# A change to a kernel

A Trainium2 kernel in raw Bass. Each change is traced through the code before it is run; then its result is given, and at the end why.

## The inputs

From the reference program:

~~~python
D_MODEL = 1024
BATCH = 1
SEQ = 512
DEPTH = 1
GRID_W = 64
CTX_LEN = 256
D_HYENA = 512
HYENA_ORDER = 2
FILTER_EMB = 33
FILTER_WIDTH = 64
FILTER_TARGET = 1e-2
FAST_DECAY_PCT = 0.3
SLOW_DECAY_PCT = 1.5
N_HEADS = 4
HEAD_DIM = 64
D_ATTN = N_HEADS * 2 * HEAD_DIM
ROPE_BASE = 10000.0
Q_BLOCK = 128
D_FF = ((8 * D_MODEL + 3 * 256 - 1) // (3 * 256)) * 256
EPS = 1e-6
OFF_Q = (HYENA_ORDER + 1) * D_HYENA
OFF_K = OFF_Q + D_ATTN
OFF_V = OFF_K + D_ATTN
OFF_G = OFF_V + D_ATTN
N_COLS = OFF_G + 2 * D_MODEL
DEPTH_2 = 2
N_MIXERS = 2
CHUNK = 128
GMLP_WIDTH = 2 * D_MODEL
GMLP_GROUPS = 8
GMLP_GROUP_DIM = GMLP_WIDTH // GMLP_GROUPS
FOX_HEAD_DIM = 64
FOX_HEADS = D_MODEL // FOX_HEAD_DIM
FOX_WIDTH = FOX_HEADS * FOX_HEAD_DIM
D_FF_2 = 4 * D_MODEL
N_GMLP = (DEPTH_2 + 1) // 2
N_FOX = DEPTH_2 // 2
RMS_EPS = 1e-6
LN_EPS = 1e-5
_drawn_inputs = setup_inputs
def setup_inputs(seed=0):
    out = dict(first_inputs(seed))
    for name, value in second_inputs(seed + 1).items():
        if name != "x":
            out[name + "_2"] = value
    return out
def setup_inputs(seed=0):
    import zlib
    import numpy as np
    out = dict(_drawn_inputs(seed))
    spreads = {}
    factors = {'g_mix_post': 2.955,
     'g_ffn_post': 3.081,
     'hy_conv_b': 8.0,
     'hy_f_b1': 3.416,
     'hy_f_b2': 2.826,
     'hy_f_freq': 8.0,
     'lambda_q1': 8.0,
     'lambda_k1': 8.0,
     'lambda_q2': 3.493,
     'att_subln_g': 4.174,
     'gmlp_ln_g_2': 7.426,
     'gmlp_ln_b_2': 7.322,
     'fox_q_g_2': 8.0,
     'fox_k_g_2': 8.0,
     'mix_norm_g_2': 3.221}
    for name, (base, spread) in spreads.items():
        noise = np.random.default_rng([zlib.crc32(name.encode()), seed]).standard_normal(out[name].shape)
        drawn = base * np.exp(spread * noise) if base else spread * noise
        out[name] = __import__('jax').numpy.asarray(drawn.astype(out[name].dtype))
    for name, factor in factors.items():
        out[name] = (out[name] * factor).astype(out[name].dtype)
    return out
~~~

## The kernel

This version passes the check below. Parts that the changes do not touch are left out, as marked.

~~~python
import math
from contextlib import ExitStack
import concourse.bass as bass
from concourse import mybir
F32 = mybir.dt.float32
F32R = mybir.dt.float32r
ALU = mybir.AluOpType
ACT = mybir.ActivationFunctionType
AX = mybir.AxisListType
P = 128
D = 1024
KD = D // P
L = 512
NT = L // P
# ... lines 15 to 17 left out
HEADS = 4
HY = 512
HC = HY // P
FF = 2816
FC = FF // P
# ... lines 23 to 26 left out
RING = 4
# ... lines 28 to 34 left out
TB, CB = {}, {}
_t, _c = 0, RING
for _n, _nt, _nc in PHASES:
    TB[_n], CB[_n] = _t, _c
# ... lines 39 to 42 left out
for _n, _w in [("g_mix_pre", 8), ("g_mix_post", 8), ("g_ffn_pre", 8), ("g_ffn_post", 8), ("b_ada", 48),
               ("conv_w", 36), ("conv_b", 12), ("subln", 1), ("ln_g", 16), ("ln_b", 16),
               ("mixn", 16), ("mlpn", 16), ("q_g", 1), ("k_g", 1), ("b_f", 1),
# ... lines 46 to 51 stand in the diff
    with ctx:
        def sb(name, shape, dt=F32):
            return ctx.enter_context(nc.sbuf_tensor(name, shape, dt))
        def sem(name):
            return ctx.enter_context(nc.semaphore(name))
        def overlay(start, specs):
            with ExitStack() as s:
                if start:
                    s.enter_context(nc.sbuf_tensor(f"gap_{specs[0][0]}", [P, start // 4], F32))
                return [s.enter_context(nc.sbuf_tensor(n, sh, dt)) for n, sh, dt in specs]
        KB = 1024
        raw = [sb(f"w_raw{i}", [P, 8, P]) for i in range(RING)]
        whi = [sb(f"w_hi{i}", [P, 8, P], F32R) for i in range(RING)]
        wlo = [sb(f"w_lo{i}", [P, 8, P], F32R) for i in range(RING)]
        xT = sb("xT", [P, KD, L])
# ... lines 67 to 69 left out
        ones_d = sb("ones_d", [P, P])
# ... lines 71 to 75 left out
        acol = sb("acol", [P, 64])
        small = sb("small", [P, 96])
        zcol = sb("zcol", [P, 1])
        epsc = sb("epsc", [P, 2])
        work = sb("work", [P, 4, L])
# ... lines 81 to 86 stand in the diff
        BIG = 32 * KB
        hh, hl = overlay(HB, [("h_hi", [P, KD, L], F32R), ("h_lo", [P, KD, L], F32R)])
        fE, fO = overlay(HB, [("filt_e", [P, NT, 2 * HY], F32), ("filt_o", [P, NT, 2 * HY], F32)])
        (ff_out,) = overlay(HB, [("ff_out", [P, KD, L], F32)])
        (ghi,) = overlay(HB, [("gate_hi", [P, 16, L], F32R)])
        Gr0, Gs0, Gr1, Gs1 = overlay(BIG, [(n, [P, NT, HY], F32) for n in ("gr0", "gs0", "gr1", "gs1")])
        Gr, Gs = [Gr0, Gr1], [Gs0, Gs1]
        C0, S0, dec, fw3, zT, fw1, fw2, hd, targ, tn, fab = overlay(BIG + 32 * KB, [
            ("c_int", [P, NT, HY], F32), ("s_int", [P, NT, HY], F32), ("decay", [P, 5, HY], F32),
# ... lines 96 to 101 stand in the diff
            ("pad0", [P, L + 2], F32), ("pad1", [P, L + 2], F32)])
        pads = [pad0, pad1]
        (pw,) = overlay(BIG + 72 * KB, [("pointwise", [P, 2, 4, L], F32)])
        zhi, zlo, ohi, olo = overlay(BIG, [("z_hi", [P, HC, L], F32R), ("z_lo", [P, HC, L], F32R),
                                           ("o_hi", [P, HC, L], F32R), ("o_lo", [P, HC, L], F32R)])
# ... lines 107 to 114 left out
        (mo,) = overlay(BIG, [("mix_out", [P, KD, L], F32)])
# ... lines 116 to 130 left out
        acc, aux = bank[0:4], bank[4:8]
# ... lines 132 to 134 left out
        w_landed = [sem(f"w_landed{i}") for i in range(RING)]
        w_hi, w_lo, w_used, ada_used, c_free = (sem(n) for n in ("w_hi", "w_lo", "w_used", "ada_used", "c_free"))
        d_cols, d_filt, d_dft, d_att, d_x, d_ws, d_wf, d_c, d_out, d_filt2 = (sem(n) for n in (
            "d_cols", "d_filt", "d_dft", "d_att", "d_x", "d_ws", "d_wf", "d_c", "d_out", "d_filt2"))
        d_cvec = sem("d_cvec")
        consts, c_silu, ada_ready, lam_prod, lam_mm, lam_exp, lam_ready = (sem(n) for n in (
            "consts", "c_silu", "ada_ready", "lam_prod", "lam_mm", "lam_exp", "lam_ready"))
        f_mm, f_arg, f_sin, f_ab, f_eo, g_mm, g_used, f_dve, f_dec = (sem(n) for n in (
# ... lines 143 to 149 stand in the diff
        v_step = sem("v_step")
        x_sg, x_g1, x_gl, x_ln, log_done = (sem(n) for n in ("x_sg", "x_g1", "x_gl", "x_ln", "log_done"))
        d_crow = [sem(f"d_crow{i}") for i in range(2)]
        kv_ev, q_rot, q_done, v_tr, v_nat = (sem(n) for n in (
            "kv_ev", "q_rot", "q_done", "v_tr", "v_nat"))
        a_s, a_mx, a_p, a_cm, a_tr, a_ev, a_o, a_sq, a_ss, a_std, a_tmp, a_hi, a_lo, a_ch = (sem(n) for n in (
            "a_s", "a_mx", "a_p", "a_cm", "a_tr", "a_ev", "a_o", "a_sq", "a_ss", "a_std", "a_tmp", "a_hi", "a_lo", "a_ch"))
        m_sg, m_t, m_sum, m_hi, m_lo = (sem(n) for n in ("m_sg", "m_t", "m_sum", "m_hi", "m_lo"))
        o_ev = sem("o_ev")
        s_silu, s_prod, s_hi, s_lo, f_ev = (sem(n) for n in ("s_silu", "s_prod", "s_hi", "s_lo", "f_ev"))
        gl, gmean, gxc, gsq, gss, gstd, grs, gvt, gv, gtr, gvn, gsp, gta, gtm, ghis, glos, gws = (sem(n) for n in (
            "g_gelu", "g_mean_mm", "g_xc", "g_sq", "g_ss", "g_std", "g_rs", "g_vt", "g_vdone", "g_tr", "g_vn",
            "g_sp", "g_ta", "g_tm", "g_his", "g_los", "g_ws"))
        gmd = sem("g_mean_done")
        m_r, m_rsq, m_rhi, m_rlo, m_dn = (sem(n) for n in ("m_relu", "m_rsq", "m_rhi", "m_rlo", "m_dn"))
        x_fl, x_lf, x_c, x_ini = (sem(n) for n in ("x_fl", "x_lf", "x_c", "x_ini"))
        x_lfv = sem("x_lfv")
        x_sq, x_ss, x_std, x_qk, x_vt, x_vtr, x_vn, x_gt, x_s, x_mk, x_mx, x_p, x_rc, x_rd, x_pn, x_pt, x_pe, x_o, x_og, x_hi, x_lo = (
            sem(n) for n in ("x_sq", "x_ss", "x_std", "x_qk", "x_vt", "x_vtr", "x_vn", "x_gt", "x_s", "x_mk",
# ... lines 169 to 188 left out
        def fox_steps(engine, step):
            step(0, None, None, 0)
            step(1, 0, None, 1)
            with engine.Fori(0, 3) as j:
                step(j * 2 + 2, j * 2 + 1, j * 2, 0)
                step(j * 2 + 3, j * 2 + 2, j * 2 + 1, 1)
            step(None, 7, 6, 0)
            step(None, None, 7, 1)
# ... lines 197 to 205 stand in the diff
            sp.dma_start(cols[:], a["cols"]).then_inc(d_cols, 16)
            sp.dma_start(cvec, a["cvec"]).then_inc(d_cvec, 16)
# ... lines 208 to 224 left out
            with sp.Fori(1, TILES // RING) as i:
                for s in range(RING):
                    sp.wait_ge(w_lo, i * RING + (s - RING + 1))
                    sp.dma_start(raw[s][:], a["w"][bass.ds(i * RING + (s + ADA_T), 1)].rearrange("o p k n -> p (o k) n")).then_inc(w_landed[s], 16)
        @block.gpsimd
        def _(g):
# ... lines 231 to 235 left out
            g.memset(epsc[:, 1:2], LN_EPS)
            g.memset(blk64[:], 0.0).then_inc(consts, 1)
# ... lines 238 to 243 stand in the diff
                    g.tensor_tensor(wlo[s][:], raw[s][:], whi[s][:].bitcast(F32), ALU.subtract).then_inc(w_lo, 1)
            g.wait_ge(d_ws, 32)
            g.affine_select(out=wsT[:], in_=wsT[:], compare_op=ALU.is_ge, fill=0.0, base=0,
                            pattern=[[0, 8], [1, P]], channel_multiplier=-1).then_inc(gws, 1)
            with g.Fori(TB["g_in"] // RING, TILES // RING) as i:
                for s in range(RING):
                    g.wait_ge(w_hi, i * RING + (s + 1))
                    g.tensor_tensor(wlo[s][:], raw[s][:], whi[s][:].bitcast(F32), ALU.subtract).then_inc(w_lo, 1)
        @block.scalar
        def _(act):
            A = nc.scalar.activation
            act.dma_start(xT[:], a["xT"]).then_inc(d_x, 16)
            act.dma_start(ident[:], a["ident"]).then_inc(d_x, 16)
            act.dma_start(rot[:], a["rot"]).then_inc(d_x, 16)
            act.dma_start(cmask[:], a["cmask"]).then_inc(d_x, 16)
            def one(ap):
                return ap.rearrange("p (o n) -> p o n", o=1)
            def hi_split(v, s, first=False):
                act.wait_ge(w_landed[s], v * 4 + (16 * (ADA_T // RING) + 16 - 4 * s))
                if not first:
                    act.wait_ge(w_used, v - (RING - 1))
                A(whi[s][:], raw[s][:], ACT.Copy).then_inc(w_hi, 1)
            roots = [0]
            def inverse_root(out, mean_square, done, eps=0, scale=1.0, W=L):
                A(std[:, 0:W], mean_square, ACT.Ln, bias=epsc[:, eps:eps + 1], scale=scale).then_inc(log_done, 1)
                roots[0] += 1
                act.wait_ge(log_done, roots[0])
                A(out, std[:, 0:W], ACT.Exp, scale=-0.5).then_inc(done, 1)
# ... lines 272 to 281 stand in the diff
                for k in range(KD):
                    act.wait_ge(nm_tmp, n * KD + k + 1)
                    A(hi_[:, k, :], tmp[k % 2][:, 0:W], ACT.Identity, bias=sh(k)).then_inc(h_hi, 1)
# ... lines 285 to 289 left out
                A(hd[0:64, :], tn[:], ACT.Sin).then_inc(f_sin, 1)
# ... lines 291 to 296 stand in the diff
                A(Gr[o][:, f, :], aux[2 * (q % 2)][:], ACT.Copy, scale=1.0 / HY)
                A(Gs[o][:, f, :], aux[2 * (q % 2) + 1][:], ACT.Copy, scale=1.0 / HY).then_inc(g_used, 1)
# ... lines 299 to 305 stand in the diff
            for u in range(12):
# ... lines 307 to 310 left out
                act.wait_ge(w_used, u + 1)
# ... lines 312 to 315 left out
                A(pads[u % 2][:, 1:L + 1], acc[u % 4][:], ACT.Copy).then_inc(c_free, 1)
            for c in range(8):
                act.wait_ge(hy_tr, c + 1)
                dst = n0 if c < 4 else n1
                A(dst[:, :, (c % 4) * P:(c % 4 + 1) * P], aux[c % 2][:].rearrange("p (t n) -> p t n", t=NT), ACT.Copy).then_inc(hy_nat, 1)
            for c in range(HC):
                act.wait_ge(hy_z, c + 1)
                A(zhi[:, c, :], tmp[c % 2][:], ACT.Copy).then_inc(hy_zhi, 1)
            act.wait_ge(hy_zlo, HC)
# ... lines 325 to 332 stand in the diff
                A(vN[:, h, 4:6, :], aux[3][:, 0:CTX].rearrange("p (t n) -> p t n", t=2), ACT.Copy).then_inc(v_nat, 1)
            for u in range(12):
                t = TB["qkv"] + u
                hi_split(t + 2, (t + 2) % RING)
                act.wait_ge(w_used, t + 1)
                if 2 <= u < 10:
                    act.wait_ge(q_done, u - 1)
# ... lines 340 to 345 stand in the diff
                    v_natural(u - 9)
            v_natural(3)
            for n in range(ATT_STEPS + 4):
                if n < ATT_STEPS:
                    if n > 1:
                        act.wait_ge(a_tr, n - 1)
                    for m in range(2):
                        b = att_col(n, m)
                        act.wait_ge(a_mx, 2 * n + m + 1)
                        A(pp[:, n % 2, m, :], scores[m][:, 0:NKEY], ACT.Exp, bias=small[:, b:b + 1], scale=0.125,
                          accum_out=small[:, b + 1:b + 2]).then_inc(a_p, 1)
# ... lines 357 to 363 left out
                if n > NT:
                    h = (n - 2) // NT - 1
                    if n % NT == 2:
                        act.wait_ge(a_o, h + 1)
                        A(sq[0][:], aux[2][:], ACT.Square).then_inc(a_sq, 1)
# ... lines 369 to 371 left out
                    if n % NT == 0 and h >= 0:
                        act.wait_ge(a_tmp, h + 1)
                        A(ohi[:, h, :], tmp[0][:], ACT.Copy).then_inc(a_hi, 1)
            act.wait_ge(a_tmp, HEADS)
            A(ohi[:, HEADS - 1, :], tmp[0][:], ACT.Copy).then_inc(a_hi, 1)
# ... lines 377 to 462 left out
            def mlp(layer, last):
# ... lines 464 to 490 left out
            def fox_act(g, a_, b_, par):
# ... lines 492 to 500 left out
                for n in range(8):
# ... lines 502 to 514 left out
                    if a_ is not None:
                        e, qi = n // 4, n % 4
                        W = (qi + 1) * P
# ... lines 518 to 541 left out
                if g is not None:
                    act.wait_ge(w_used, v0 + 4)
# ... lines 544 to 552 left out
            for k in range(KD):
                act.wait_ge(c_free, CB["dn1b"] + k + 1)
                act.dma_start(a["out"][:, k, :], xT[:, k, :]).then_inc(d_out, 16)
            act.wait_ge(d_out, 16 * KD)
        @block.tensor
        def _(pe):
            mm = nc.tensor.matmul
            def tile(v, s, bank_, xh, xl, blocks=8, start=True, stop=True, last=True, first_block=0, free=None):
                pe.wait_ge(w_lo, v + 1)
                if free is not None:
                    pe.wait_ge(c_free, free)
                for k in range(blocks):
                    b = first_block + k
                    m1 = mm(bank_, whi[s][:, b, :], xh[k], start=start and k == 0, stop=False)
                    mm(bank_, whi[s][:, b, :], xl[k], start=False, stop=False)
                    m1 = mm(bank_, wlo[s][:, b, :], xh[k], start=False, stop=stop and k == blocks - 1)
                if last:
                    m1.then_inc(w_used, 1)
# ... lines 571 to 581 stand in the diff
            pe.wait_ge(consts, 2)
            pe.wait_ge(lam_prod, 1)
            mm(acc[1][:, 0:2], ones[0:64, :], small[0:64, 4:6], start=True, stop=True).then_inc(lam_mm, 1)
            pe.wait_ge(f_sin, 1)
# ... lines 586 to 591 stand in the diff
                    pe.wait_ge(f_dec, p - 1)
                for d in range(2):
                    m1 = mm(aux[2 * (p % 2) + d][:], hd[0:65, t * P:(t + 1) * P], fw3[:, (2 * o + d) * HY:(2 * o + d + 1) * HY],
# ... lines 595 to 597 left out
            for q in range(8):
# ... lines 599 to 601 left out
                for r, (mat, src) in enumerate(((C0, fE), (S0, fO))):
                    for t in range(NT):
                        m1 = mm(aux[2 * (q % 2) + r][:], mat[:, t, f * P:(f + 1) * P], src[:, t, o * HY:(o + 1) * HY],
# ... lines 605 to 614 stand in the diff
                pe.wait_ge(hy_conv, c + 1)
                if c >= 2:
# ... lines 617 to 622 left out
            pe.wait_ge(c_free, CB["qkv"])
            for o in range(2):
# ... lines 625 to 635 left out
                for t in range(NT):
                    for r, (mat, y) in enumerate(((Cm, Gr[o]), (Sm, Gs[o]))):
                        for f in range(4):
                            lhs, rhs = (mat, y) if o == 0 else (y, mat)
# ... lines 640 to 648 stand in the diff
                    pe.wait_ge(q_done, u)
                mm(aux[2][:], rot[:], qe[:, u % 2, 0:L], start=True, stop=True).then_inc(q_rot, 1)
            def v_transposes(h):
                pe.wait_ge(c_free, CB["qkv"] + h + 9)
                pe.wait_ge(kv_ev, h + 5)
                if h == 0:
                    pe.wait_ge(q_done, 8)
# ... lines 656 to 658 left out
                    b = aux[2] if t < 4 else aux[3]
                    m1 = nc.tensor.transpose(b[:, (t % 4) * P:(t % 4 + 1) * P], qe[:, h % 2, t * P:(t + 1) * P], ident[:])
# ... lines 661 to 666 stand in the diff
                        pe.wait_ge(kv_ev, u - 5)
                    for k in range(KD):
                        b = aux[u % 2][:, 0:CTX]
                        mm(b, whi[v % 4][:, k, :], hch[:, k, :], start=k == 0, stop=False)
# ... lines 671 to 676 stand in the diff
                    v_transposes(u - 9)
            v_transposes(3)
            pe.wait_ge(c_free, CB["mix"])
            pe.wait_ge(kv_ev, 8)
            pe.wait_ge(q_done, 8)
            pe.wait_ge(v_nat, 4)
            for n in range(ATT_STEPS + 4):
                if n < ATT_STEPS:
                    h, qi = n // NT, n % NT
                    for m in range(2):
                        if n:
                            pe.wait_ge(a_p, 2 * n + m - 1)
                        r = slice(64 * m, 64 * m + 64)
                        mm(scores[m][:, 0:L], qT[r, h, qi * P:(qi + 1) * P], kT[r, h, 0:L], start=True, stop=True)
                        mm(scores[m][:, L:NKEY], qT[r, h, qi * P:(qi + 1) * P], kT[r, h, L:NKEY], start=True, stop=True).then_inc(a_s, 1)
# ... lines 692 to 699 left out
                if n > NT and n % NT in (1, 2):
# ... lines 701 to 703 left out
                    half = n % NT - 1
                    for t in range(3 * half, 3 * half + 3):
                        m1 = mm(aux[2][:], vN[:, h, t, :], aT[:, t, :], start=t == 0, stop=t == KT - 1)
                    if half:
                        m1.then_inc(a_o, 1)
# ... lines 709 to 715 stand in the diff
                    c = i * 16 + (CB["mix"] + 4 * jj)
# ... lines 717 to 722 stand in the diff
            pe.wait_ge(m_lo, KD)
            with pe.Fori(0, 2) as i:
                for s in range(4):
# ... lines 726 to 734 stand in the diff
            pe.wait_ge(s_lo, FC)
            with pe.Fori(0, 2) as i:
                for cc in range(4):
                    for part in range(3):
                        n0_, n1_ = 8 * part, min(8 * part + 8, FC)
                        s = (3 * cc + part) % 4
                        tile(i * 12 + (TB["down"] + 3 * cc + part), s, acc[cc][:], chunks(hidh, n0_, n1_), chunks(hidl, n0_, n1_),
                             blocks=n1_ - n0_, start=part == 0, stop=part == 2,
# ... lines 743 to 752 stand in the diff
            pe.wait_ge(c_free, CB["g_in"] + 16)
            for c in range(16):
                m1 = mm(aux[0][:], ones_d[:], vT[:, c, :], start=c == 0, stop=c == 15)
            m1.then_inc(gmean, 1)
            g_in(16)
            for c in range(16):
                pe.wait_ge(gsq, c + 1)
                mm(aux[1][:], ones_d[:], sq[c % 2][:], start=c == 0, stop=c == 15).then_inc(gss, 1)
            pe.wait_ge(c_free, CB["g_out"])
# ... lines 762 to 782 left out
            def wide(name, xh, xl):
                with pe.Fori(0, 2) as i:
                    for cc in range(4):
                        for part in range(2):
                            tile(i * 8 + (TB[name] + 2 * cc + part), (2 * cc + part) % 4, acc[cc][:], chunks(xh, 8 * part, 8 * part + 8),
                                 chunks(xl, 8 * part, 8 * part + 8), start=part == 0, stop=part == 1,
                                 free=i * 4 + (CB[name] + cc - 3) if part == 0 else None)
            wide("g_out", ghi, glo)
# ... lines 791 to 805 stand in the diff
            pe.wait_ge(d_wf, 16)
            for part in (hh, hl):
                for k in range(KD):
                    m1 = mm(aux[0][0:16, :], wf[:, k, :], part[:, k, :].bitcast(F32), start=part is hh and k == 0, stop=part is hl and k == KD - 1)
            m1.then_inc(x_fl, 1)
            pe.wait_ge(c_free, CB["fox"])
            pe.wait_ge(x_lf, 1)
            def fox_pe(g, a_, b_, par):
                ap_ = 1 - par
                def half(n):
# ... lines 816 to 821 left out
                    tile(g * RING + (TB["fox"] + s), s, acc[s][:], chunks(hh, 4 * part, 4 * part + 4), chunks(hl, 4 * part, 4 * part + 4),
                         blocks=4, first_block=4 * part, start=part == 0, stop=part == 1, last=part == 1)
# ... lines 824 to 846 left out
                for n in range(8):
# ... lines 848 to 859 left out
                    if g is not None and n == 3:
# ... lines 861 to 865 left out
                        mm(aux[3][:], blk64[:], fsq[:, 0, :], start=True, stop=True).then_inc(x_ss, 1)
                    if g is not None and n == 4:
# ... lines 868 to 870 left out
                        mm(acc[3][:], blk64[:], fsq[:, 1, :], start=True, stop=True).then_inc(x_ss, 1)
# ... lines 872 to 885 left out
            pe.wait_ge(c_free, CB["fox_out"])
            pe.wait_ge(x_lo, KD)
            with pe.Fori(0, 2) as i:
# ... lines 889 to 895 stand in the diff
            V = nc.vector
            TT = V.tensor_tensor
            STT = V.scalar_tensor_tensor
            step = [0]
            def then(ins):
                step[0] += 1
                ins.then_inc(v_step, 1)
# ... lines 903 to 916 stand in the diff
                def lo_of(k):
                    v.wait_ge(h_hi, n * KD + k + 1)
                    STT(out=lo_[:, k, :], in0=tmp[k % 2][:, 0:W], scalar=sh(k), in1=hi_[:, k, :].bitcast(F32), op0=ALU.add,
                        op1=ALU.subtract).then_inc(h_lo, 1)
                for k in range(KD):
                    if k >= 2:
                        lo_of(k - 2)
                        v.wait_ge(h_lo, n * KD + k - 1)
                    STT(out=tmp[k % 2][:, 0:W], in0=src[:, k, :], scalar=g(k), in1=rstd[:, 0:W], op0=ALU.mult, op1=ALU.mult).then_inc(nm_tmp, 1)
                lo_of(KD - 2)
                lo_of(KD - 1)
# ... lines 928 to 938 stand in the diff
            V.tensor_scalar(small[:, 6:7], col("subln"), 1.0 - LAM_INIT, None, ALU.mult)
            V.tensor_scalar(small[:, 7:8], col("q_g"), 0.125, None, ALU.mult)
            for j in range(2):
                v.wait_ge(f_mm, j + 1)
                then(V.tensor_scalar(targ[:], aux[j][0:64, :], col(("fb1", "fb2")[j], rows=64), col("freq", rows=64), ALU.add, ALU.mult))
# ... lines 944 to 947 left out
                V.tensor_scalar(tn[:], targ[:], 3.1415925, -3.1415925, ALU.min, ALU.max).then_inc(f_arg, 1)
# ... lines 949 to 995 left out
            for u in range(12):
                v.wait_ge(c_free, CB["hyena"] + u + 1)
                p = pads[u % 2]
                dst = uT[:, u, :] if u < 8 else x2T[:, u - 8, :]
# ... lines 1000 to 1002 left out
                STT(out=dst, in0=p[:, 2:L + 2], scalar=w(2), in1=tmp[1][:], op0=ALU.mult, op1=ALU.add).then_inc(hy_conv, 1)
            v.wait_ge(hy_nat, 8)
            def z_lo(c):
                v.wait_ge(hy_zhi, c + 1)
                TT(zlo[:, c, :], tmp[c % 2][:], zhi[:, c, :].bitcast(F32), ALU.subtract).then_inc(hy_zlo, 1)
            for o in range(2):
                for f in range(4):
# ... lines 1010 to 1019 left out
                    TT(gs, t[2], t[3], ALU.add).then_inc(hy_y, 1)
                for t in range(NT):
# ... lines 1022 to 1024 left out
                    else:
                        if t >= 2:
                            z_lo(t - 2)
                            v.wait_ge(hy_zlo, t - 1)
                        TT(tmp[t % 2][:], acc[t][:], x2T[:, t, :], ALU.mult).then_inc(hy_z, 1)
# ... lines 1030 to 1037 stand in the diff
                    v.wait_ge(q_done, u)
                TT(r1[:], qe[:, u % 2, 0:L], cosT[:], ALU.mult)
# ... lines 1040 to 1045 stand in the diff
                        b = att_col(n, m)
                        v.wait_ge(a_s, 2 * n + m + 1)
                        then(V.reduce_max(small[:, b + 2:b + 3], scores[m][:, 0:NKEY], AX.X))
                        V.tensor_scalar(small[:, b:b + 1], small[:, b + 2:b + 3], -0.125, None, ALU.mult).then_inc(a_mx, 1)
                if 1 <= n <= ATT_STEPS:
                    b0, b1 = att_col(n - 1, 0), att_col(n - 1, 1)
                    v.wait_ge(a_p, 2 * n)
# ... lines 1053 to 1057 left out
                    STT(out=p0, in0=p1, scalar=small[:, b1 + 2:b1 + 3], in1=p0, op0=ALU.mult, op1=ALU.add).then_inc(a_cm, 1)
                if n > NT:
                    h = (n - 3) // NT - 1
                    if n % NT == 3:
                        v.wait_ge(a_std, h + 1)
                        if h:
                            v.wait_ge(a_lo, h)
                        STT(out=tmp[0][:], in0=aux[2][:], scalar=small[:, 6:7], in1=rstd[:], op0=ALU.mult, op1=ALU.mult).then_inc(a_tmp, 1)
                    if n % NT == 0 and h >= 0:
                        v.wait_ge(a_hi, h + 1)
                        TT(olo[:, h, :], tmp[0][:], ohi[:, h, :].bitcast(F32), ALU.subtract).then_inc(a_lo, 1)
            v.wait_ge(a_hi, HEADS)
            TT(olo[:, HEADS - 1, :], tmp[0][:], ohi[:, HEADS - 1, :].bitcast(F32), ALU.subtract).then_inc(a_lo, 1)
            with v.Fori(0, 2) as i:
                for jj in range(4):
                    b = jj % 2
                    v.wait_ge(m_sg, i * 4 + (jj + 1))
                    v.wait_ge(w_used, i * 12 + (TB["mix"] + 3 * jj + 3))
                    TT(mt[:, b, 0, :], sgm[:, b, 0, :], acc[2][:], ALU.mult)
                    TT(mt[:, b, 1, :], sgm[:, b, 1, :], acc[3][:], ALU.mult).then_inc(c_free, 4)
                    v.wait_ge(c_free, i * 16 + (CB["mix"] + 4 * jj + 4))
                    TT(mt[:, b, 0, :], mt[:, b, 0, :], mt[:, b, 1, :], ALU.add).then_inc(m_sum, 1)
# ... lines 1080 to 1086 stand in the diff
                        d = dst[:, bass.ds(i * 4 + s, 1), :]
                        if add:
# ... lines 1089 to 1096 stand in the diff
            norm_apply("ffn_pre")
            with v.Fori(0, FC // 2) as i:
                for p in range(2):
                    v.wait_ge(s_silu, i * 2 + (p + 1))
                    v.wait_ge(w_used, i * 4 + (TB["gateup"] + 2 * p + 2))
                    TT(tmp[p][:], sil[:, p, :], acc[2 * p + 1][:], ALU.mult).then_inc(c_free, 2)
# ... lines 1103 to 1109 stand in the diff
            norm_apply("g_mix")
# ... lines 1111 to 1120 left out
            for c in range(16):
# ... lines 1122 to 1124 left out
                TT(gt[:, c % 2, 0, :].rearrange("p (t n) -> p t n", n=P), acc[c % 4][:].rearrange("p (t n) -> p t n", n=P),
                   bsb[:, c // 2:c // 2 + 1, :].to_broadcast([P, NT, P]), ALU.add).then_inc(gta, 1)
                v.wait_ge(gta, c + 1)
# ... lines 1128 to 1134 stand in the diff
                for half in range(2):
                    n = 16 * (layer * 2 + half)
                    with v.Fori(0, 4) as i:
                        for s in range(4):
                            v.wait_ge(c_free, i * 4 + (CB[f"up{layer}{'ab'[half]}"] + s + 1))
                            TT(tmp[s % 2][:], sq[s % 2][:], sq[s % 2][:], ALU.mult).then_inc(m_rsq, 1)
# ... lines 1141 to 1147 stand in the diff
            norm_dve("fox")
            norm_apply("fox")
            v.wait_ge(x_lf, 4)
            then(V.memset(lf[:, 2, :], 1.0))
            then(STT(out=lf[:, 3, :], in0=lf[:, 0, :], scalar=0.0, in1=lf[:, 1, :], op0=ALU.min, op1=ALU.subtract))
            V.tensor_tensor_scan(cpos[:], lf[:, 2, :], lf[:, 3, :], 0.0, ALU.mult, ALU.add).then_inc(x_c, 1)
            v.wait_ge(x_c, 1)
            V.tensor_scalar(cneg[:], cpos[:], -1.0, None, ALU.mult).then_inc(x_c, 1)
            v.wait_ge(x_c, 2)
            def fox_dve(g, a_, b_, par):
# ... lines 1158 to 1171 left out
                for n in range(8):
                    if a_ is not None:
                        e, qi = n // 4, n % 4
                        W = (qi + 1) * P
                        b = aux[qi % 2]
                        v.wait_ge(x_s, a_ * 8 + (n + 1))
                        TT(b[:, qi * P:W], b[:, qi * P:W], cmask[:], ALU.add).then_inc(x_mk, 1)
                        v.wait_ge(x_mk, a_ * 8 + (n + 1))
                        V.reduce_max(small[:, 56 + n:57 + n], b[:, 0:W], AX.X).then_inc(x_rc, 1)
                        v.wait_ge(x_rc, a_ * 8 + (n + 1))
                        V.tensor_scalar(small[:, 40 + n:41 + n], small[:, 56 + n:57 + n], -1.0, None, ALU.mult).then_inc(x_mx, 1)
                        if n == 0:
                            v.wait_ge(x_gt, a_ + 1)
                            V.tensor_scalar(fsg[:, ap_, :], fsg[:, ap_, :], 1e18, 1.0, ALU.min, ALU.add).then_inc(x_g1, 1)
# ... lines 1186 to 1188 left out
                    if b_ is not None:
                        if n == 2:
                            head_out(b_, par, 1)
                        if n == 4:
                            v.wait_ge(x_hi, b_ + 1)
                            TT(fol[:, bass.ds(b_, 1), :], one(fog[:]), foh[:, bass.ds(b_, 1), :].bitcast(F32), ALU.subtract).then_inc(x_lo, 1)
                    if g is not None and n in (5, 6):
                        normalize(n - 5)
                    if a_ is not None:
                        v.wait_ge(x_p, a_ * 8 + (n + 1))
                        V.reciprocal(small[:, 64 + n:65 + n], small[:, 48 + n:49 + n]).then_inc(x_rd, 1)
                        v.wait_ge(x_rd, a_ * 8 + (n + 1))
                        V.tensor_scalar(fp[:, qi % 2, 0:W], fp[:, qi % 2, 0:W], small[:, 64 + n:65 + n], None, ALU.mult).then_inc(x_pn, 1)
# ... lines 1202 to 1208 stand in the diff
def _tables(np):
    k = np.arange(L) + 0.5
# ... lines 1211 to 1240 left out
def _layout(np, x):
    w_in = _blocks(np, x["w_in"][0])
    gate, up = _blocks(np, x["w_ffn_gate"][0]), _blocks(np, x["w_ffn_up"][0])
    hy_up, att_up = _blocks(np, x["w_hy_up"][0]), _blocks(np, x["w_att_up"][0])
    down = _blocks(np, x["w_ffn_down"][0])
    g_in, g_out = _blocks(np, x["gmlp_w_in_2"][0]), _blocks(np, x["gmlp_w_out_2"][0])
    fox = _blocks(np, x["fox_w_in_2"][0][:, :4096])
# ... lines 1248 to 1273 left out
    for layer in range(2):
        w1, w2 = _blocks(np, x["mlp_w1_2"][layer]), _blocks(np, x["mlp_w2_2"][layer])
        for half in range(2):
# ... lines 1277 to 1298 left out
    for name, src in (("q_g", "fox_q_g_2"), ("k_g", "fox_k_g_2")):
# ... lines 1300 to 1334 left out
~~~

## The check

Each version is built for the chip and then run in the instruction-level simulator with its race detector on. The run must end, and the outputs must be finite and agree with the reference within bounds. A version can fail by a data race, a semaphore race, a deadlock, NaN or inf, wrong values, a read of memory that it has not written, or a refusal by the build. The simulator fills memory that was never written with NaN and refuses most reads of bytes that still belong to an earlier tile.

## Change 1, to the kernel above

~~~diff
--- before.py
+++ after.py
@@ -46,6 +46,7 @@
                ("lam_q", 2), ("lam_k", 2), ("fb1", 1), ("fb2", 1), ("freq", 1)]:
     COLS[_n] = NCOLS
     NCOLS += _w
+AFTER_POST = ["ffn_pre", "g_mix"]
 NORMS = ["mix_pre", "ctx", "mix_post", "ffn_pre", "ffn_post", "g_mix", "mlp0", "fox", "mlp1"]
 def build(nc, a):
     ctx = ExitStack()
@@ -81,6 +82,7 @@
         sq = [work[:, i, :] for i in range(2)]
         tmp = [work[:, 2 + i, :] for i in range(2)]
         std = sb("std", [P, L])
+        ssq = sb("ssq", [P, L])
         rstd = sb("rstd", [P, L])
         cvec = work[:].rearrange("p (w a) n -> p w (a n)", w=2)
         HB = 0
@@ -96,6 +98,7 @@
             ("fw3", [65, 2048], F32), ("zT", [33, L], F32), ("fw1", [33, 64], F32), ("fw2", [64, 64], F32),
             ("hd", [65, L], F32), ("targ", [64, L], F32), ("tn", [64, L], F32), ("fab", [P, 2, 2, HY], F32)])
         hb, prod = overlay(BIG + 83 * KB, [("hbias", [1, 2, HY], F32), ("ada_prod", [P, D], F32)])
+        (xsq,) = overlay(BIG, [("x_sq_pool", [P, L], F32)])
         Cm, Sm, n0, n1, x2T, uT, pad0, pad1 = overlay(BIG + 32 * KB, [
             ("c_half", [P, NT, HY], F32), ("s_half", [P, NT, HY], F32), ("n0", [P, NT, HY], F32),
             ("n1", [P, NT, HY], F32), ("x2T", [P, HC, L], F32), ("uT", [P, 8, L], F32),
@@ -143,7 +146,7 @@
             "f_mm", "f_arg", "f_sin", "f_ab", "f_eo", "g_mm", "g_used", "f_dve", "f_dec"))
         nm_sq, nm_sum, nm_std, nm_rstd, nm_tmp, h_hi, h_lo, x_new = (sem(n) for n in (
             "nm_sq", "nm_sum", "nm_std", "nm_rstd", "nm_tmp", "h_hi_s", "h_lo_s", "x_new"))
-        acol_ready = sem("acol_ready")
+        nm_ssq, nm_dsq, nm_used, x_squared = (sem(n) for n in ("nm_ssq", "nm_dsq", "nm_used", "x_squared"))
         hy_pad, hy_conv, hy_tr, hy_nat = (sem(n) for n in ("hy_pad", "hy_conv", "hy_tr", "hy_nat"))
         hy_u, hy_pw, hy_y, hy_inv, hy_yd, hy_z, hy_zhi, hy_zlo = (sem(n) for n in (
             "hy_u", "hy_pw", "hy_y", "hy_inv", "hy_yd", "hy_z", "hy_zhi", "hy_zlo"))
@@ -197,9 +200,10 @@
         ATT_STEPS = HEADS * NT
         def att_col(n, m):
             return 8 + 8 * (n % 2) + 4 * m
+        SUMMED = [n for n in NORMS if n not in AFTER_POST]
+        EVAC = SUMMED[2:]
+        POST = ["mix_post", "ffn_post"]
         PRE = [n for n in NORMS if n not in ("mix_post", "ffn_post")]
-        POST = ["mix_post", "ffn_post"]
-        TAIL = "dn1b"
         block = ctx.enter_context(nc.Block())
         @block.sync
         def _(sp):
@@ -238,6 +242,16 @@
             g.wait_ge(consts, 1)
             g.memset(blk64[0:64, 0:64], 1.0 / 64)
             g.memset(blk64[64:128, 64:128], 1.0 / 64).then_inc(consts, 1)
+            g.wait_ge(consts, 2)
+            g.wait_ge(d_x, 64)
+            for k in range(KD):
+                if k == 0:
+                    g.tensor_tensor(ssq[:], xT[:, 0, :], xT[:, 0, :], ALU.mult).then_inc(nm_ssq, 1)
+                    continue
+                g.wait_ge(nm_ssq, k)
+                g.tensor_tensor(xsq[:], xT[:, k, :], xT[:, k, :], ALU.mult).then_inc(x_squared, 1)
+                g.wait_ge(x_squared, k)
+                g.tensor_tensor(ssq[:], ssq[:], xsq[:], ALU.add).then_inc(nm_ssq, 1)
             with g.Fori(0, TB["g_in"] // RING) as i:
                 for s in range(RING):
                     g.wait_ge(w_hi, i * RING + (s + 1))
@@ -272,10 +286,19 @@
             def roots_table():
                 act.preload_act_table_set("natural_log_exp_and_others")
             def norm_act(name):
-                n = NORMS.index(name)
-                act.wait_ge(nm_sum, n * KD + KD)
                 W = norm_of(name)[5]
-                inverse_root(rstd[:, 0:W], aux[3][:, 0:W], nm_std, W=W)
+                if name in AFTER_POST:
+                    m = AFTER_POST.index(name)
+                    for k in range(KD):
+                        act.wait_ge(x_new, m * KD + k + 1)
+                        if k >= 2:
+                            act.wait_ge(nm_used, m * KD + k - 1)
+                        A(sq[k % 2][:], xT[:, k, :], ACT.Square).then_inc(nm_sq, 1)
+                    act.wait_ge(nm_used, m * KD + KD)
+                else:
+                    act.wait_ge(nm_sum, SUMMED.index(name) + 1)
+                bank_ = acc[3] if name == "mix_pre" else aux[3]
+                inverse_root(rstd[:, 0:W], bank_[:, 0:W], nm_std, W=W)
             def norm_apply_act(name):
                 n = PRE.index(name)
                 _, _, sh, hi_, _, W = norm_of(name)
@@ -291,6 +314,7 @@
             roots_table()
             act.wait_ge(lam_mm, 1)
             A(small[:, 0:2], acc[1][:, 0:2], ACT.Exp).then_inc(lam_exp, 1)
+            norm_act("mix_pre")
             for q in range(8):
                 o, f = q // 4, q % 4
                 act.wait_ge(g_mm, q + 1)
@@ -299,7 +323,6 @@
             act.wait_ge(g_mm, 8)
             act.dma_start(Cm[:], a["dft"][2]).then_inc(d_dft, 16)
             act.dma_start(Sm[:], a["dft"][3]).then_inc(d_dft, 16)
-            norm_act("mix_pre")
             hi_split(0, 0, True)
             hi_split(1, 1, True)
             norm_apply_act("mix_pre")
@@ -325,8 +348,6 @@
             act.dma_start(cxT[:], a["ctxT"]).then_inc(d_att, 16)
             act.dma_start(cosT[:], a["rope"][0]).then_inc(d_att, 16)
             act.dma_start(sinT[:], a["rope"][1]).then_inc(d_att, 16)
-            norm_act("ctx")
-            norm_apply_act("ctx")
             def v_natural(h):
                 act.wait_ge(v_tr, h + 1)
                 A(vN[:, h, 0:4, :], aux[2][:].rearrange("p (t n) -> p t n", t=4), ACT.Copy)
@@ -340,6 +361,10 @@
                 if u >= 10:
                     act.wait_ge(v_tr, u - 9)
                 A(qe[:, u % 2, 0:L], acc[t % 4][:], ACT.Copy).then_inc(c_free, 1)
+                if u == 1:
+                    norm_act("ctx")
+                if u == 2:
+                    norm_apply_act("ctx")
                 if u >= 4:
                     A(kT[:, u - 4, L:NKEY] if u < 8 else qe[:, u % 2, L:NKEY], aux[u % 2][:, 0:CTX], ACT.Copy).then_inc(kv_ev, 1)
                 if u >= 9:
@@ -571,11 +596,32 @@
             def chunks(t, n0, n1):
                 return [t[:, k, :] for k in range(n0, n1)]
             def norm_pe(name):
-                n = NORMS.index(name)
                 W = norm_of(name)[5]
+                if name in AFTER_POST:
+                    m = AFTER_POST.index(name)
+                    for k in range(KD):
+                        pe.wait_ge(nm_sq, m * KD + k + 1)
+                        mm(aux[3][:], ones_d[:], sq[k % 2][:], start=k == 0, stop=k == KD - 1).then_inc(nm_used, 1)
+                else:
+                    pe.wait_ge(nm_ssq, (SUMMED.index(name) + 1) * KD)
+                    bank_ = acc[3] if name == "mix_pre" else aux[3]
+                    mm(bank_[:, 0:W], ones_d[:], ssq[:, 0:W], start=True, stop=True).then_inc(nm_sum, 1)
+            def first_tiles(v, norm):
+                n = PRE.index(norm)
+                pe.wait_ge(w_lo, v + 2)
                 for k in range(KD):
-                    pe.wait_ge(nm_sq, n * KD + k + 1)
-                    mm(aux[3][:, 0:W], ones_d[:], sq[k % 2][:, 0:W], start=k == 0, stop=k == KD - 1).then_inc(nm_sum, 1)
+                    pe.wait_ge(h_lo, n * KD + k + 1)
+                    for s in range(2):
+                        mm(acc[s][:], whi[s][:, k, :], hh[:, k, :], start=k == 0, stop=False)
+                        mm(acc[s][:], whi[s][:, k, :], hl[:, k, :], start=False, stop=False)
+                        m1 = mm(acc[s][:], wlo[s][:, k, :], hh[:, k, :], start=False, stop=k == KD - 1)
+                        if k == KD - 1:
+                            m1.then_inc(w_used, 1)
+            def first_group(name, norm):
+                pe.wait_ge(c_free, CB[name])
+                first_tiles(TB[name], norm)
+                for s in range(2, 4):
+                    tile(TB[name] + s, s, acc[s][:], *H)
             H = (chunks(hh, 0, KD), chunks(hl, 0, KD))
             pe.wait_ge(d_filt, 48)
             mm(aux[0][0:64, :], fw1[:], zT[:], start=True, stop=True).then_inc(f_mm, 1)
@@ -586,6 +632,7 @@
             mm(aux[1][0:64, :], fw2[:], hd[0:64, :], start=True, stop=True).then_inc(f_mm, 1)
             pe.wait_ge(f_sin, 2)
             pe.wait_ge(d_filt2, 80)
+            norm_pe("mix_pre")
             for p in range(8):
                 o, t = p // 4, p % 4
                 if p >= 2:
@@ -605,10 +652,8 @@
                                 start=t == 0, stop=t == NT - 1)
                 m1.then_inc(g_mm, 1)
             pe.wait_ge(g_used, 8)
-            norm_pe("mix_pre")
-            pe.wait_ge(h_lo, KD)
-            pe.wait_ge(c_free, RING)
-            for u in range(12):
+            first_group("hyena", "mix_pre")
+            for u in range(4, 12):
                 tile(u, u % 4, acc[u % 4][:], *H, free=CB["hyena"] + u - 3)
             pe.wait_ge(d_x, 64)
             for c in range(8):
@@ -640,9 +685,6 @@
                             m1 = mm(acc[t][:], lhs[:, f, t * P:(t + 1) * P], rhs[:, f, :],
                                     start=(r == 0 and f == 0), stop=(r == 1 and f == 3))
                     m1.then_inc(hy_inv, 1)
-            norm_pe("ctx")
-            pe.wait_ge(h_lo, 2 * KD)
-            pe.wait_ge(hy_z, HC)
             def rotate(u):
                 pe.wait_ge(c_free, CB["qkv"] + u + 1)
                 if u:
@@ -661,6 +703,10 @@
                 m1.then_inc(v_tr, 1)
             for u in range(12):
                 v = TB["qkv"] + u
+                if u < 4:
+                    pe.wait_ge(hy_z, u + 1)
+                if u == 4:
+                    pe.wait_ge(h_lo, 2 * KD)
                 tile(v, v % 4, acc[v % 4][:], *H, free=CB["qkv"] + u - 3, last=u < 4)
                 if u >= 4:
                     if u >= 6:
@@ -671,6 +717,8 @@
                         mm(b, whi[v % 4][:, k, :], hcl[:, k, :], start=False, stop=False)
                         m1 = mm(b, wlo[v % 4][:, k, :], hch[:, k, :], start=False, stop=k == KD - 1)
                     m1.then_inc(w_used, 1)
+                if u == 1:
+                    norm_pe("ctx")
                 if 1 <= u < 9:
                     rotate(u - 1)
                 if u >= 9:
@@ -709,7 +757,7 @@
                 if n > NT and n % NT == 3:
                     pe.wait_ge(a_sq, h + 1)
                     mm(aux[3][:], ones_hd[:], sq[0][:], start=True, stop=True).then_inc(a_ss, 1)
-            pe.wait_ge(a_lo, HEADS)
+            pe.wait_ge(a_p, 2 * ATT_STEPS)
             with pe.Fori(0, 2) as i:
                 for jj in range(4):
                     v = i * 12 + (TB["mix"] + 3 * jj)
@@ -717,6 +765,8 @@
                     tile(v, (3 * jj) % 4, acc[0][:], *H, free=c - 3)
                     tile(v + 1, (3 * jj + 1) % 4, acc[1][:], *H)
                     s = (3 * jj + 2) % 4
+                    if jj == 0:
+                        pe.wait_ge(a_lo, HEADS)
                     tile(v + 2, s, acc[2][:], chunks(zhi, 0, 4), chunks(zlo, 0, 4), blocks=4, last=False)
                     tile(v + 2, s, acc[3][:], chunks(ohi, 0, 4), chunks(olo, 0, 4), blocks=4, first_block=4)
             pe.wait_ge(c_free, CB["wout"])
@@ -726,9 +776,8 @@
                     tile(i * 4 + (TB["wout"] + s), s, acc[s][:], chunks(mxh, 0, KD), chunks(mxl, 0, KD), free=i * 4 + (CB["wout"] + s - 3))
             norm_pe("mix_post")
             norm_pe("ffn_pre")
-            pe.wait_ge(h_lo, 3 * KD)
-            pe.wait_ge(c_free, CB["gateup"])
-            with pe.Fori(0, FC // 2) as i:
+            first_group("gateup", "ffn_pre")
+            with pe.Fori(1, FC // 2) as i:
                 for s in range(4):
                     tile(i * 4 + (TB["gateup"] + s), s, acc[s][:], *H, free=i * 4 + (CB["gateup"] + s - 3))
             pe.wait_ge(c_free, CB["down"])
@@ -743,10 +792,10 @@
                              free=i * 4 + (CB["down"] + cc - 3) if part == 0 else None)
             norm_pe("ffn_post")
             norm_pe("g_mix")
-            pe.wait_ge(h_lo, 4 * KD)
-            pe.wait_ge(c_free, CB["g_in"])
             def g_in(first):
-                with pe.Fori(0, 4) as i:
+                if first == 0:
+                    first_group("g_in", "g_mix")
+                with pe.Fori(1 if first == 0 else 0, 4) as i:
                     for s in range(4):
                         tile(i * 4 + (TB["g_in"] + first + s), s, acc[s][:], *H, free=i * 4 + (CB["g_in"] + first + s - 3))
             g_in(0)
@@ -791,15 +840,17 @@
             def mlp(layer):
                 for half in range(2):
                     up, dn = f"up{layer}{'ab'[half]}", f"dn{layer}{'ab'[half]}"
-                    pe.wait_ge(c_free, CB[up])
-                    with pe.Fori(0, 4) as i:
+                    if half == 0:
+                        first_group(up, f"mlp{layer}")
+                    else:
+                        pe.wait_ge(c_free, CB[up])
+                    with pe.Fori(1 if half == 0 else 0, 4) as i:
                         for s in range(4):
                             tile(i * 4 + (TB[up] + s), s, acc[s][:], *H, free=i * 4 + (CB[up] + s - 3))
                     pe.wait_ge(c_free, CB[dn])
                     pe.wait_ge(m_rlo, 16 * (layer * 2 + half + 1))
                     wide(dn, mh, ml)
             norm_pe("mlp0")
-            pe.wait_ge(h_lo, 5 * KD)
             mlp(0)
             norm_pe("fox")
             pe.wait_ge(h_lo, 6 * KD)
@@ -889,7 +940,6 @@
                 for s in range(4):
                     tile(i * 4 + (TB["fox_out"] + s), s, acc[s][:], chunks(foh, 0, KD), chunks(fol, 0, KD), free=i * 4 + (CB["fox_out"] + s - 3))
             norm_pe("mlp1")
-            pe.wait_ge(h_lo, 7 * KD)
             mlp(1)
         @block.vector
         def _(v):
@@ -903,14 +953,19 @@
                 v.wait_ge(v_step, step[0])
             def one(ap):
                 return ap.rearrange("p (o n) -> p o n", o=1)
-            def norm_dve(name):
-                n = NORMS.index(name)
+            def sum_squares(name):
                 src, W = norm_of(name)[0], norm_of(name)[5]
                 for k in range(KD):
-                    if k >= 2:
-                        v.wait_ge(nm_sum, n * KD + k - 1)
-                    TT(sq[k % 2][:, 0:W], src[:, k, 0:W], src[:, k, 0:W], ALU.mult).then_inc(nm_sq, 1)
-                v.wait_ge(nm_std, n + 1)
+                    if k == 0:
+                        then(TT(ssq[:, 0:W], src[:, 0, 0:W], src[:, 0, 0:W], ALU.mult))
+                        continue
+                    then(TT(sq[0][:, 0:W], src[:, k, 0:W], src[:, k, 0:W], ALU.mult))
+                    m1 = TT(ssq[:, 0:W], ssq[:, 0:W], sq[0][:, 0:W], ALU.add)
+                    if k < KD - 1:
+                        then(m1)
+                m1.then_inc(nm_ssq, KD)
+            def norm_dve(name):
+                v.wait_ge(nm_std, NORMS.index(name) + 1)
             def norm_apply(name):
                 n = PRE.index(name)
                 src, g, sh, hi_, lo_, W = norm_of(name)
@@ -928,11 +983,11 @@
                 v.wait_ge(h_lo, n * KD + KD)
             def residual(name):
                 src, g = norm_of(name)[0:2]
+                n = POST.index(name)
                 for k in range(KD):
                     then(STT(out=tmp[k % 2][:], in0=src[:, k, :], scalar=g(k), in1=rstd[:], op0=ALU.mult, op1=ALU.mult))
-                    m1 = TT(xT[:, k, :], xT[:, k, :], tmp[k % 2][:], ALU.add)
-                    if k == KD - 1:
-                        then(m1)
+                    TT(xT[:, k, :], xT[:, k, :], tmp[k % 2][:], ALU.add).then_inc(x_new, 1)
+                v.wait_ge(x_new, (n + 1) * KD)
             V.memset(hd[64:65, :], 1.0)
             v.wait_ge(d_cols, 16)
             TT(small[0:64, 4:6], col("lam_q", 0, 2, 64), col("lam_k", 0, 2, 64), ALU.mult).then_inc(lam_prod, 1)
@@ -1030,8 +1085,7 @@
             z_lo(2)
             z_lo(3)
             v.wait_ge(d_att, 48)
-            norm_dve("ctx")
-            norm_apply("ctx")
+            sum_squares("ctx")
             for u in range(8):
                 v.wait_ge(c_free, CB["qkv"] + u + 1)
                 if u:
@@ -1040,6 +1094,10 @@
                 v.wait_ge(q_rot, u + 1)
                 then(TT(r2[:], aux[2][:], sinT[:], ALU.mult))
                 TT(qT[:, u, :] if u < 4 else kT[:, u - 4, 0:L], r1[:], r2[:], ALU.add).then_inc(q_done, 1)
+                if u == 1:
+                    v.wait_ge(q_done, 2)
+                    norm_dve("ctx")
+                    norm_apply("ctx")
             for n in range(ATT_STEPS + 4):
                 if n < ATT_STEPS:
                     for m in range(2):
@@ -1080,7 +1138,10 @@
                     v.wait_ge(m_hi, i * 4 + (jj + 1))
                     TT(mxl[:, bass.ds(i * 4 + jj, 1), :], one(mt[:, b, 0, :]), mxh[:, bass.ds(i * 4 + jj, 1), :].bitcast(F32),
                        ALU.subtract).then_inc(m_lo, 1)
-            def evacuate(name, dst, n_tiles, add=False):
+            def evacuate(name, dst, n_tiles, add=False, norm=None):
+                if norm:
+                    e = EVAC.index(norm)
+                    V.memset(ssq[:], 0.0)
                 with v.Fori(0, 2) as i:
                     for s in range(4):
                         v.wait_ge(w_used, i * (4 * n_tiles) + (TB[name] + n_tiles * (s + 1)))
@@ -1089,8 +1150,13 @@
                             TT(d, one(acc[s][:]), d, ALU.add).then_inc(c_free, 1)
                         else:
                             V.tensor_copy(d, one(acc[s][:])).then_inc(c_free, 1)
+                        if norm:
+                            v.wait_ge(c_free, i * 4 + (CB[name] + s + 1))
+                            TT(one(sq[0][:]), d, d, ALU.mult).then_inc(nm_dsq, 1)
+                            v.wait_ge(nm_dsq, i * 4 + (e * KD + s + 1))
+                            TT(ssq[:], ssq[:], sq[0][:], ALU.add).then_inc(nm_ssq, 1)
                 v.wait_ge(c_free, CB[name] + 8)
-            evacuate("wout", mo, 1)
+            evacuate("wout", mo, 1, norm="mix_post")
             norm_dve("mix_post")
             residual("mix_post")
             norm_dve("ffn_pre")
@@ -1103,7 +1169,7 @@
                     v.wait_ge(s_hi, i * 2 + (p + 1))
                     TT(hidl[:, bass.ds(i * 2 + p, 1), :], one(tmp[p][:]), hidh[:, bass.ds(i * 2 + p, 1), :].bitcast(F32),
                        ALU.subtract).then_inc(s_lo, 1)
-            evacuate("down", ff_out, 3)
+            evacuate("down", ff_out, 3, norm="ffn_post")
             norm_dve("ffn_post")
             residual("ffn_post")
             norm_dve("g_mix")
@@ -1128,7 +1194,7 @@
                 TT(gt[:, c % 2, 1, :], gt[:, c % 2, 0, :], guT[:, c, :], ALU.mult).then_inc(gtm, 1)
             g_lo(14)
             g_lo(15)
-            evacuate("g_out", xT, 2, add=True)
+            evacuate("g_out", xT, 2, add=True, norm="mlp0")
             norm_dve("mlp0")
             norm_apply("mlp0")
             def mlp(layer):
@@ -1141,7 +1207,7 @@
                             v.wait_ge(m_rhi, i * 4 + (n + s + 1))
                             TT(ml[:, bass.ds(i * 4 + s, 1), :], one(tmp[s % 2][:]), mh[:, bass.ds(i * 4 + s, 1), :].bitcast(F32),
                                ALU.subtract).then_inc(m_rlo, 1)
-                    evacuate(f"dn{layer}{'ab'[half]}", xT, 2, add=True)
+                    evacuate(f"dn{layer}{'ab'[half]}", xT, 2, add=True, norm="fox" if layer == 0 and half == 1 else None)
             mlp(0)
             V.memset(qa[64:66, :, :], 1.0).then_inc(x_ini, 1)
             V.memset(ka[64:66, :, :], 1.0).then_inc(x_ini, 1)
@@ -1202,7 +1268,7 @@
             fox_steps(v, fox_dve)
             v.wait_ge(x_lo, 8)
             V.memset(tmp[1][:, 0:1], 0.0).then_inc(c_free, 32)
-            evacuate("fox_out", xT, 1, add=True)
+            evacuate("fox_out", xT, 1, add=True, norm="mlp1")
             norm_dve("mlp1")
             norm_apply("mlp1")
             mlp(1)
~~~

### Trace

1. Hunks in order.
- `AFTER_POST` names ffn_pre and g_mix.
- `ssq` is a new [128,512] fp32 buffer, 2 KiB per partition. `xsq` is 2 KiB at BIG, under Gr0.
- Semaphores `nm_ssq, nm_dsq, nm_used, x_squared` are added; `acol_ready` and `TAIL` go.
- Lists `SUMMED`, `EVAC`, `POST` are set.
- GpSimd squares xT for mix_pre.
- ACT: `norm_act` is rewritten, mix_pre moves before the G copies, and ctx moves into qkv u=1/2.
- PE: `norm_pe` is rewritten, `first_tiles` and `first_group` are new. mix_pre goes to acc[3], ctx to u==1. The `hy_z`, `h_lo` and `a_lo` waits move.
- Vector: `sum_squares`, `residual` with `x_new`, ctx after rotation u==1, and squares inside `evacuate`.

2. Space. The largest printed overlay is c_half..pad1: 65536 + 57344 + 4112 = 126992 B. Printed persistent tensors: rings 49152, xT 16384, ones_d 512, acol 256, small 384, tiny columns about 64, work 8192, std/ssq/rstd 6144, together 81088. That is 208080 B against about 212992 usable (the Trainium skill's SBUF page gives about 208 KiB). Lines 67-69 and 71-75 are left out. ident, rot, cmask, ones, ones_hd and blk64 at 512 B each plus cols near 850 B would bring it to about 212000. The fit is close and cannot be formed exactly, so this stays open as a risk.

3. GpSimd mix_pre. It waits `d_x, 64`, so all four ACT loads have landed. k=0 writes ssq, nm_ssq=1. k=1 waits nm_ssq 1, writes xsq, waits x_squared 1, adds, nm_ssq=2. k=7 waits 7, ends at 8. Every read of xsq and every rewrite is behind a completion wait. Operands are SBUF fp32, legal there.

4. Does xsq clash with Gr0? Gr0 is first written in the q loop on ACT, after `norm_act("mix_pre")` waits `nm_sum` 1. PE raises that after nm_ssq 8, which follows the last read of xsq. The chain is complete. Other printed early buffers start at BIG+32 KiB or above, or lie below BIG.

5. acc[3] for mix_pre: the filter matmuls use aux[0..3], lambda uses acc[1]. acc[3] is next written by hyena tile 3, after `first_tiles` saw h_lo 8, itself after nm_std. ACT issues f_sin and reads lam_mm before waiting nm_sum, and PE reaches norm_pe after f_sin 2, so no cycle forms.

6. Counts of nm_ssq. SUMMED = mix_pre, ctx, mix_post, ffn_post, mlp0, fox, mlp1. PE waits 8, 16, 24, 32, 40, 48, 56. Producers: Pool 8; `sum_squares` one increment of 8; each evacuate 2x4. Vector's ctx increment comes after its nm_std 1, so Pool's private waits cannot be met by it. nm_std keeps the NORMS order, since ACT still runs the norms in that order.

7. `sum_squares("ctx")`: k=0 goes through `then`. k=1..6 square, wait, add, wait. k=7 leaves the last add with the nm_ssq increment alone. ssq was last read by the mix_pre matmul, and vector already waited nm_std 1. Clean.

8. `evacuate` with norm. Is `memset(ssq)` ordered before the first add? The copy's c_free and the square's nm_dsq are both later vector completions and are waited first. i=0,s=0 of mix_post: c_free CB+1, nm_dsq 1; i=1,s=3: CB+8, nm_dsq 8. ffn_post e=1 starts at 9; mlp1 e=4 ends at 40. The next square rewrites sq[0] only after the following copy's completion, hence after the previous add. The c_free threshold cannot be met early, because PE's own phase waits precede w_used. The old ssq reader was closed by the previous nm_std wait.

9. AFTER_POST. Residual increments x_new per k. ACT waits m*8+k+1, and from k=2 waits nm_used m*8+k-1, so square k-2 has been consumed by PE. For m=1 the first waits are x_new 9 and nm_sq 9. PE's rewrite of aux[3] follows a Square issued after the preceding Ln was waited through log_done. rstd is rewritten after nm_used 8, which needs x_new 8, so residual has finished reading it.

10. `first_tiles`. PRE indices 0, 2, 3, 4, 6 give h_lo bases 0, 16, 24, 32, 48, matching the removed waits. w_lo v+2 needs two tiles split ahead: hyena splits 0 and 1 before applying. Elsewhere the ACT lines are partly left out; the printed loops run two ahead. At k=7 tile 0's last matmul increments w_used before tile 1's. ACT u=0 splits tile 2 and then waits w_used 1, so the ring moves. Fori now starts at 1: i=1,s=0 waits CB+1, correct. `g_in(16)` still starts at 0.

11. qkv. TB["qkv"]=12, so u uses acc[u]. `hy_z, u+1` frees acc[u] after vector's product on that bank; other banks may still be read, which is no conflict. The `tile` call writes only acc here. ACT's qe copy is still behind `hy_zlo, HC`, so overlays of the hyena data are not overwritten early.

12. Can ctx deadlock? PE: tile 12, tile 13, norm_pe waits nm_ssq 16 (vector, before its u loop), rotate(0). ACT u=1 copies, then waits nm_sum 2. Tile 14 was split at ACT u=0, so PE runs tile 14 and rotate(1) after c_free+2 and q_done 1. Vector finishes q_done 2, waits nm_std 2, applies. ACT u=2 needs w_used 15 and q_done 1, both available, then applies with vector. PE tile 15 was split at ACT u=1; rotate(2) waits c_free+3, already given. PE u=4 waits h_lo 16, which arrives. No cycle.

13. Buffers in that overlap. aux[3] is read by Ln at ACT u=1 and next written by v_transposes(0), behind kv_ev 5, later on ACT. tmp is rewritten after `v.wait_ge(q_done, 2)`. Whether cxT shares bytes with qe or qT stands in left-out overlays and is not visible.

14. Mix. `a_p, 32` covers every exp, and each exp waited its max, so score banks are idle before acc[0], acc[1] are written. zhi/ohi reads and acc[2], acc[3] come after `a_lo, HEADS`. ACT's sigmoid may now precede the last olo subtraction, which still reads tmp[0] and ohi. The placement of sgm is left out; ACT has passed a_tmp 4, so all else of attention but ACT's own last copy into ohi has finished.

15. Weighing. No printed line yields a fault. The risks are the byte total with ssq and hidden overlaps of cxT or sgm. The riskiest new access is xsq under Gr0, closed by `act.wait_ge(nm_sum, SUMMED.index(name) + 1)`. The forecast is that the version passes.

Verdict before the run: it passes the check (chance of passing: 80 in 100).

### Result

The version passed the check.

## Why change 1 passed

A near version failed with a data race:

~~~text
RaceCondition: Serialization hazard (Pool instruction with Q7 core 0 writing SBUF partitions 64-79 then Pool instruction with Q7 core 4 writing SBUF partitions 64-79): the earlier instruction is Pool instruction #13 and engine Pool is only synchronized with Pool instructions through #11 when the current instruction issues; two Q7 cores both reading, or both writing, the same 16 SBUF partitions at the same time can corrupt data and hang the Pool engine (seen on trn2 hardware). Make the Pool engine wait for the earlier instruction's completion before it issues the current one.
Earlier instruction:
[cut]
~~~

From that version to this one:

~~~diff
--- before.py
+++ after.py
@@ -243,4 +243,5 @@
             g.memset(blk64[0:64, 0:64], 1.0 / 64)
             g.memset(blk64[64:128, 64:128], 1.0 / 64).then_inc(consts, 1)
+            g.wait_ge(consts, 2)
             g.wait_ge(d_x, 64)
             for k in range(KD):
~~~

The place that could most easily have broken is the seam on Pool between the old memsets and the new squares. `g.memset(blk64[64:128, 64:128], 1.0 / 64).then_inc(consts, 1)` starts at partition 64, so its cores are counted from there and core 0 writes partitions 64-79. The new `g.tensor_tensor(ssq[:], ...)` starts at partition 0, so core 4 writes partitions 64-79.

`g.wait_ge(consts, 2)` keeps them apart. The printed increments are one on the whole-tile memset and one on this memset, so 2 means that the latter has completed.

The near version lacks only that line. Its message names core 0, then core 4, on partitions 64-79, with Pool synchronized only through #11. Likely #13 is this memset, #11 the zeroing memset covered by `g.wait_ge(consts, 1)`, and the later instruction the first square; the message is cut before it names them. `g.wait_ge(d_x, 64)` waits for loads and says nothing about Pool. That the buffers differ does not help.

The deciding rule, that two Q7 cores must not both read or both write the same 16 partitions at once, comes from the message. The GPSIMD skill page supplies the ground: consecutive Pool instructions are no barrier between cores.

The trace in hindsight. The trace never reached the line that decides the case. Step 1 does not list `g.wait_ge(consts, 2)`, and step 3 starts at `d_x, 64` and checks only ssq and xsq, not the memset just before them. Step 15 gives "xsq under Gr0" as the riskiest access, a real chain but not the seam that broke the near version.

Steps 2, 10, 13 and 14 rest partly on left-out lines: the byte total, the splits ahead, the bytes of cxT and the placement of sgm. The pass settles that the build found room and that no checked race came from those overlaps in the simulator; it proves nothing about the chip.

To carry over. When Pool work starting at partition 0 is added after a Pool instruction whose operand starts at another partition, count each one's cores from its own start partition and look for a wait on the earlier one's completion, even if they share no buffer.
